# A change to a kernel

A Trainium2 kernel in Tile. Each change is traced through the code before it is run; then its result is given, and at the end why.

## The inputs

From the reference program:

~~~python
D_MODEL = 1024
BATCH = 1
SEQ = 512
DEPTH = 2
D_MIX = D_MODEL
CONV_DIM = D_MIX // 2
CONV_GROUPS = 8
CONV_WIDTH = 31
GLA_HEADS = 4
GLA_VAL_DIM = D_MIX // 2
GLA_HEAD_V = GLA_VAL_DIM // GLA_HEADS
GLA_KEY_DIM = GLA_VAL_DIM // 2
GLA_HEAD_K = GLA_KEY_DIM // GLA_HEADS
GATE_RANK = 16
GATE_TAU = 16.0
GLA_CHUNK = 64
IN_COLS = 2 * CONV_DIM + 2 * GLA_KEY_DIM + 2 * GLA_VAL_DIM + GATE_RANK
MEM_LEN = 256
X_HEADS = 4
X_HEAD_DIM = D_MODEL // X_HEADS
D_FF = int(math.ceil(8 * D_MODEL / 3 / 256) * 256)
DEEPNORM_ALPHA = (2 * DEPTH) ** 0.25
DEEPNORM_BETA = (8 * DEPTH) ** -0.25
LN_EPS = 1e-5
kernel_name = "hybrid_conv_gla_deepnorm_trunk"
_drawn_inputs = setup_inputs
def setup_inputs(seed: int = 0) -> dict:
    key = jax.random.key(seed)
    ks = jax.random.split(key, 24)
    nrm = lambda k, shape, scale: jax.random.normal(k, shape, jnp.float32) * scale
    gain = lambda k, shape: 1.0 + nrm(k, shape, 0.02)
    L = DEPTH
    return {
        "x": nrm(ks[0], (BATCH, SEQ, D_MODEL), 1.0),
        "mem": nrm(ks[1], (BATCH, MEM_LEN, D_MODEL), 1.0),
        "ln0_g": gain(ks[2], (D_MODEL,)),
        "ln0_b": nrm(ks[3], (D_MODEL,), 0.02),
        "w_in": nrm(ks[4], (L, D_MODEL, IN_COLS), D_MODEL ** -0.5),
        "w_a2": nrm(ks[5], (L, GATE_RANK, GLA_KEY_DIM), GATE_RANK ** -0.5),
        "b_a": nrm(ks[6], (L, GLA_KEY_DIM), 0.01),
        "conv_w": nrm(ks[7], (L, CONV_WIDTH, CONV_DIM), CONV_WIDTH ** -0.5),
        "conv_b": nrm(ks[8], (L, CONV_DIM), 0.02),
        "conv_ln_g": gain(ks[9], (L, CONV_DIM)),
        "conv_ln_b": nrm(ks[10], (L, CONV_DIM), 0.02),
        "gla_norm_g": gain(ks[11], (L, GLA_HEAD_V)),
        "w_mix_out": nrm(ks[12], (L, D_MIX, D_MODEL), DEEPNORM_BETA * D_MIX ** -0.5),
        "ln1_g": gain(ks[13], (L, D_MODEL)),
        "ln1_b": nrm(ks[14], (L, D_MODEL), 0.02),
        "w_xq": nrm(ks[15], (L, D_MODEL, D_MODEL), D_MODEL ** -0.5),
        "w_xkv": jnp.concatenate([
            nrm(ks[16], (L, D_MODEL, D_MODEL), D_MODEL ** -0.5),
            nrm(jax.random.fold_in(ks[16], 1), (L, D_MODEL, D_MODEL), DEEPNORM_BETA * D_MODEL ** -0.5)], axis=-1),
        "w_xo": nrm(ks[17], (L, D_MODEL, D_MODEL), DEEPNORM_BETA * D_MODEL ** -0.5),
        "ln2_g": gain(ks[18], (L, D_MODEL)),
        "ln2_b": nrm(ks[19], (L, D_MODEL), 0.02),
        "w_ffn_in": nrm(ks[20], (L, D_MODEL, 2 * D_FF), D_MODEL ** -0.5),
        "w_ffn_out": nrm(ks[21], (L, D_FF, D_MODEL), DEEPNORM_BETA * D_FF ** -0.5),
        "ln3_g": gain(ks[22], (L, D_MODEL)),
        "ln3_b": nrm(ks[23], (L, D_MODEL), 0.02),
    }
def setup_inputs(seed=0):
    import zlib
    import numpy as np
    out = dict(_drawn_inputs(seed))
    spreads = {}
    factors = {'b_a': 8.0, 'conv_b': 6.678, 'conv_ln_g': 24.45, 'conv_ln_b': 24.628, 'gla_norm_g': 21.96}
    for name, (base, spread) in spreads.items():
        noise = np.random.default_rng([zlib.crc32(name.encode()), seed]).standard_normal(out[name].shape)
        drawn = base * np.exp(spread * noise) if base else spread * noise
        out[name] = __import__('jax').numpy.asarray(drawn.astype(out[name].dtype))
    for name, factor in factors.items():
        out[name] = (out[name] * factor).astype(out[name].dtype)
    return out
~~~

## The kernel

This version passes the check below. Parts that the changes do not touch are left out, as marked.

~~~python
from contextlib import ExitStack
import numpy as np
import concourse.bacc as _bacc
import concourse.bass as bass
import concourse.tile as _tile
from concourse import mybir
from concourse._compat import with_exitstack
from concourse.bass_utils import run_bass_kernel_spmd
from concourse.masks import make_identity
F32 = mybir.dt.float32
F32R = mybir.dt.float32r
I32 = mybir.dt.int32
U8 = mybir.dt.uint8
AF = mybir.ActivationFunctionType
ALU = mybir.AluOpType
AX = mybir.AxisListType
P = 128
T = 512
D = 1024
L = 2
NT = T // P
NK = D // P
CD = 512
CW = 31
DFF = 2816
MEM = 256
CH = 64
RANK = 16
NCH = T // CH
XH = 4
ALPHA = (2 * L) ** 0.25
EPS = 1e-5
TAU = 16.0
QSCALE = 0.125
XSCALE = 1.0 / 16.0
RING = 4
NBLK = 15
RAW = 4
TMP = 4
EVB = 6
HP = 1500
NR = CW + 5
VS = (256.0 / 3.0) ** 2
BANKS = {"acc": 4, "tr": 2, "cv": 2}
@with_exitstack
def trunk(ctx: ExitStack, tc, a, out):
    nc = tc.nc
    PE, ACT, DVE, POOL = nc.tensor, nc.scalar, nc.vector, nc.gpsimd
    const = ctx.enter_context(tc.tile_pool(name="const", bufs=1))
    lay = ctx.enter_context(tc.tile_pool(name="lay", bufs=1))
    small = ctx.enter_context(tc.tile_pool(name="small", bufs=4))
    tmp = ctx.enter_context(tc.tile_pool(name="tmp", bufs=TMP))
    evp = ctx.enter_context(tc.tile_pool(name="evp", bufs=EVB))
    stage = ctx.enter_context(tc.tile_pool(name="stage", bufs=RAW))
    quad = ctx.enter_context(tc.tile_pool(name="quad", bufs=4))
    ring = ctx.enter_context(tc.tile_pool(name="ring", bufs=RING))
    blk = ctx.enter_context(tc.tile_pool(name="blk", bufs=NBLK))
    psum = ctx.enter_context(tc.tile_pool(name="psum", bufs=2, space=bass.MemoryType.PSUM))
    def f(ap):
        return ap.bitcast(F32)
    def bank(name, tag="acc"):
        return psum.tile([P, 512], F32, tag=tag, name=name, bufs=BANKS[tag])
    def block(shape, dt, name):
        return blk.tile(shape, dt, tag="b", name=name)
    def quarter(shape, name):
        return quad.tile(shape, F32, tag="s", name=name)
    ident = const.tile([P, P], F32, name="ident")
    make_identity(nc, ident)
    causal = const.tile([P, CH], U8, name="causal")
    causal_f = const.tile([P, CH], F32, name="causal_f")
    POOL.memset(causal_f, 1.0)
    for i in range(2):
        POOL.affine_select(
            out=causal_f[i * CH:(i + 1) * CH], in_=causal_f[i * CH:(i + 1) * CH], pattern=[[1, CH]], base=0,
            channel_multiplier=-1, compare_op=ALU.is_ge, fill=0.0,
        )
    DVE.tensor_copy(causal, causal_f)
    reset = const.tile([P, T], F32, name="reset")
    DVE.memset(reset, 1.0)
    DVE.memset(reset[:, 0::CH], 0.0)
    junk = const.tile([P, P], F32, name="junk")
    h = [const.tile([P, D], F32, name=f"h{i}") for i in range(NT)]
    def split(hi, lo, src, eng=DVE):
        ACT.activation(hi, src, AF.Copy)
        eng.tensor_sub(lo, src, f(hi))
    wlo = [[POOL, DVE], 0]
    def wlo_engines(*engs):
        wlo[0], wlo[1] = engs, 0
    def wlo_next():
        e = wlo[0][wlo[1] % len(wlo[0])]
        wlo[1] += 1
        return e
    def new_hT(name):
        return [[block([P, 4, T], F32R, f"hT{j}{i}_{name}") for i in range(2)] for j in range(2)]
    def mov_hT(hT):
        return lambda kt: (hT[0][kt // 4][:, kt % 4, :], hT[1][kt // 4][:, kt % 4, :])
    def wchunk(src, nk, ncol, name, resident=False):
        raw = stage.tile([P, 1024], F32, tag="raw", name=f"raw_{name}")
        rv = raw.rearrange("p (k c) -> p k c", k=nk)
        nc.sync.dma_start(rv, src.rearrange("(k p) c -> p k c", p=P))
        if resident:
            w = block([P, 2, 1024], F32R, f"w_{name}")
        else:
            w = ring.tile([P, 2, 1024], F32R, tag="w", name=f"w_{name}")
        split(w[:, 0, :], w[:, 1, :], raw, wlo_next())
        return (
            w[:, 0, :].rearrange("p (k c) -> p k c", k=nk),
            w[:, 1, :].rearrange("p (k c) -> p k c", k=nk),
        )
    def mm3(o, lh, ll, rh, rl, start, stop):
        PE.matmul(o, lh, rh, start=start, stop=False)
        PE.matmul(o, lh, rl, start=False, stop=False)
        PE.matmul(o, ll, rh, start=False, stop=stop)
    def rstd_of(v, n, name):
        y = small.tile([P, n], F32, tag=f"ny{n}", name=f"y_{name}")
        t = small.tile([P, n], F32, tag=f"nt{n}", name=f"t_{name}")
        s = small.tile([P, n], F32, tag=f"ns{n}", name=f"s_{name}")
        DVE.tensor_scalar(y.bitcast(I32), v.bitcast(I32), -0.5, 1597463007.0 - 2.0 ** 31, ALU.mult, ALU.add)
        def vyy():
            if n > 1:
                DVE.tensor_mul(t, y, v)
                DVE.tensor_mul(t, t, y)
            else:
                DVE.scalar_tensor_tensor(t, y, v, y, ALU.mult, ALU.mult)
# ... lines 125 to 130 left out
    def bcast_row(dst, src_row, n, q):
        q.dma_start(dst, src_row.unsqueeze(0).to_broadcast([P, n]))
    def load_gb(g, b, name, q=nc.sync):
        gb = block([P, 2, D], F32, f"gb_{name}")
        bcast_row(gb[:, 0, :], g, D, q)
        bcast_row(gb[:, 1, :], b, D, q)
        return gb
    def ln_stats(tt, name, n=2):
        return small.tile([P, n, 6], F32, tag=f"st{n}", name=f"st_{name}{tt}")
    def layer_norm(tt, st, gb, name, hT=None, store=None):
        ht = h[tt]
        mv = small.tile([P, 2], F32, tag="mv", name=f"mv_{name}{tt}")
        DVE.bn_aggr(mv, st)
        v = small.tile([P, 1], F32, tag="v", name=f"v_{name}{tt}")
        DVE.tensor_scalar(v, mv[:, 1:2], EPS, VS, ALU.add, ALU.mult)
        tail = store is not None and tt == NT - 1
        for i in range(2):
            s = slice(i * 512, (i + 1) * 512)
            DVE.scalar_tensor_tensor(
                ht[:, s], ht[:, s], mv[:, 0:1], gb[:, 0, s], ALU.subtract, ALU.mult)
        y = rstd_of(v, 1, f"{name}{tt}")
        for i in range(2):
            for c0 in range(i * 512, (i + 1) * 512, 256 if tail else 512):
                s = slice(c0, c0 + (256 if tail else 512))
                DVE.scalar_tensor_tensor(ht[:, s], ht[:, s], y, gb[:, 1, s], ALU.mult, ALU.add)
                if store is not None:
                    (nc.scalar if c0 % 512 else nc.sync).dma_start(store[:, s], ht[:, s])
            if hT is None:
                continue
            pt = bank(f"lt_{name}{tt}_{i}", tag="tr")
            for k in range(4):
                c = (i * 4 + k) * P
                PE.transpose(pt[:, k * P:(k + 1) * P], ht[:, c:c + P], ident)
            pv = pt.rearrange("p (k t) -> p k t", k=4)
            if callable(hT):
                hT(i, tt, pv)
                continue
            ts_ = slice(tt * P, (tt + 1) * P)
            split(hT[0][i][:, :, ts_], hT[1][i][:, :, ts_], pv)
    def proj_feat(w, mov, specs, name, n=T, halves=False):
        work = []
        for si, (c0, ncol, evac) in enumerate(specs):
# ... lines 173 to 176 left out
            work.append((kk, wcs, banks, evac))
        parts = [(0, n // 2), (n // 2, n)] if halves else [(0, n)]
        for t0, t1 in parts:
            for kk, wcs, banks, evac in work:
                for ci, (wh, wl) in enumerate(wcs):
                    for m, bk in enumerate(banks):
                        ms = slice(m * P, (m + 1) * P)
                        for k in range(kk):
                            kt = ci * kk + k
                            mh, ml = mov(kt)
                            mm3(bk[:, t0:t1], wh[:, k, ms], wl[:, k, ms], mh[:, t0:t1],
                                ml[:, t0:t1], kt == 0, kt == NK - 1)
                if t1 == n:
                    with tc.high_priority(offset=HP):
                        for m, bk in enumerate(banks):
                            evac(m, bk[:, :n])
    def proj_tok(w, mov, c0, evac, name, groups=((0, 1), (2, 3))):
        wcs = [wchunk(w[ci * 2 * P:(ci + 1) * 2 * P, c0:c0 + 512], 2, 512, f"{name}{ci}") for ci in range(4)]
        for grp in groups:
            banks = {tt: bank(f"pt_{name}_{tt}") for tt in grp}
            for ci, (wh, wl) in enumerate(wcs):
                for tt in grp:
                    tsl = slice(tt * P, (tt + 1) * P)
                    for k in range(2):
                        kt = ci * 2 + k
                        mh, ml = mov(kt)
                        mm3(banks[tt], mh[:, tsl], ml[:, tsl], wh[:, k, :], wl[:, k, :],
                            kt == 0, kt == NK - 1)
            with tc.high_priority(offset=HP):
                for tt in grp:
                    evac(tt, banks[tt])
            yield
    def run(gen):
        for _ in gen:
            pass
    def out_proj(w, stat, name, scale, norm=None, fin=False):
        nk = len(stat)
        wcs = [wchunk(w[k * P:(k + 1) * P, :], 1, D, f"{name}{k}", resident=k >= RING) for k in range(nk)]
        for tt in range(NT):
            tsl = slice(tt * P, (tt + 1) * P)
            last = tt == NT - 1
            cols = ((0, 512), (512, 768), (768, D)) if last and fin else ((0, 512), (512, D))
            bks = [bank(f"po_{name}_{tt}_{c}") for c in range(len(cols))]
            order = [(k, c) for c in range(len(cols)) for k in range(nk)] if last else \
                [(k, c) for k in range(nk) for c in range(len(cols))]
            for k, c in order:
                wh, wl = wcs[k]
                cs = slice(*cols[c])
                mm3(bks[c][:, :cols[c][1] - cols[c][0]], stat[k][0][:, tsl], stat[k][1][:, tsl],
                    wh[:, 0, cs], wl[:, 0, cs], k == 0, k == nk - 1)
            sw = 256 if last and fin else 512
            st = ln_stats(tt, name, D // sw) if norm is not None else None
            for c, (c0, c1) in enumerate(cols):
                DVE.scalar_tensor_tensor(h[tt][:, c0:c1], h[tt][:, c0:c1], scale, bks[c][:, :c1 - c0],
                                         ALU.mult, ALU.add)
                if norm is not None:
                    for x0 in range(c0, c1, sw):
                        DVE.bn_stats(st[:, x0 // sw, :], h[tt][:, x0:x0 + sw])
            if norm is not None:
                norm(tt, st)
    def add_into(dst, src):
        POOL.dma_start(dst, src, accum_op=ALU.add)
    class Quads:
        def __init__(self, name):
            self.name = name
            self.b = {(i, t): block([P, 2, 4, 256], F32R, f"B{i}{t}_{name}") for t in range(2) for i in range(2)}
            self.raw = {n: quarter([P, 4, 256], f"q{n}_{name}") for n in ("11", "21", "12")}
            self.d = {n: block([P, 2, 4, 256], F32R, f"{n}_{name}") for n in ("T3", "T1", "T2", "T4")}
            self.late = []
        def split_t(self, n, src, s, neg=False):
            hi, lo = self.d[n][:, 0, :, s], self.d[n][:, 1, :, s]
            if neg:
                ACT.activation(hi, src, AF.Copy, scale=-1.0)
                DVE.scalar_tensor_tensor(lo, src, -1.0, f(hi), ALU.mult, ALU.subtract)
            else:
                split(hi, lo, src)
        def take(self, i, tt, pv):
            s = slice((tt % 2) * P, (tt % 2 + 1) * P)
            b = self.b[i, tt // 2]
            r11, r21, r12 = (self.raw[n][:, :, s] for n in ("11", "21", "12"))
            split(b[:, 0, :, s], b[:, 1, :, s], pv)
            if tt < 2:
                ACT.activation((r11, r21)[i], pv, AF.Copy)
            elif i == 0:
                ACT.activation(r12, pv, AF.Copy)
                DVE.tensor_sub(r11, r11, pv)
                self.split_t("T1", r11, s)
            else:
                DVE.tensor_add(r11, r11, pv)
                DVE.tensor_sub(r12, pv, r12)
                def rest():
                    DVE.tensor_sub(r21, r11, r21)
                    self.split_t("T3", r12, s)
                    self.split_t("T2", r11, s, neg=True)
                    self.split_t("T4", r21, s)
                self.late.append(rest)
        def combine(self):
            for rest in self.late:
                rest()
            self.t = [self.d[n] for n in ("T3", "T1", "T2", "T4")]
    def load_quarter(w, kh, c0, name, raw=None):
        if raw is None:
            raw = stage.tile([P, 1024], F32, tag="raw", name=f"raw_{name}")
        nc.sync.dma_start(raw.rearrange("p (k c) -> p k c", k=4),
                          w[kh * 512:(kh + 1) * 512, c0:c0 + 256].rearrange("(k p) c -> p k c", p=P))
        return raw
    def split_quarter(raw, name):
        w = ring.tile([P, 2, 4, 256], F32R, tag="w", name=f"w_{name}")
        flat = w.rearrange("p j k c -> p j (k c)")
        split(flat[:, 0], flat[:, 1], raw)
        return w
    def swiglu_plain(w, q, j, ph, pl, name):
        ws = [[split_quarter(load_quarter(w, kh, c0, f"g{c0}{kh}_{name}"), f"g{c0}{kh}_{name}") for kh in range(2)]
              for c0 in (j * P, DFF + j * P)]
        banks = [[bank(f"pp_f{j}{g}{m}_{name}") for m in range(2)] for g in range(2)]
        for t in range(2):
            for g in range(2):
                for kh in range(2):
                    for m in range(2):
                        ms = slice(m * P, (m + 1) * P)
                        for k in range(4):
                            mm3(banks[g][m][:, t * 256:(t + 1) * 256], ws[g][kh][:, 0, k, ms], ws[g][kh][:, 1, k, ms],
                                q.b[kh, t][:, 0, k, :], q.b[kh, t][:, 1, k, :],
                                kh == 0 and k == 0, kh == 1 and k == 3)
        out = []
        with tc.high_priority(offset=HP):
            for m in range(2):
                sg = tmp.tile([P, T], F32, tag="t", name=f"sg{j}{m}_{name}")
                ACT.activation(sg, banks[0][m], AF.Silu)
                DVE.tensor_mul(sg, sg, banks[1][m])
                split(ph[:, m, :], pl[:, m, :], sg)
                out.append((ph[:, m, :], pl[:, m, :]))
        return out
    def swiglu_seven(w, q, j, ph, pl, i0, name):
        n = lambda s: f"{s}{j}_{name}"
        cg, cu = j * P, DFF + j * P
        s1, s2, s3 = (quarter([P, 1024], n(f"s{i}")) for i in range(1, 4))
        r11 = load_quarter(w, 0, cg, n("a11"))
        load_quarter(w, 0, cu, n("s1"), s1)
        r22 = load_quarter(w, 1, cu, n("a22"))
        r12 = load_quarter(w, 1, cg, n("a12"))
        w1 = split_quarter(r11, n("a11"))
        DVE.tensor_add(s3, s1, r11)
        add_into(s1, r22)
        DVE.tensor_add(s2, s1, r11)
        w7 = split_quarter(s3, n("s3"))
        w6 = split_quarter(s2, n("s2"))
        add_into(s2, r12)
        w2 = split_quarter(r12, n("a12"))
        w5 = split_quarter(s1, n("s1"))
        w3 = split_quarter(s2, n("s4"))
        w4 = split_quarter(r22, n("a22"))
        t3, t1, t2, t4 = q.t
        def product(wq, b, banks, start, stop):
            for m in range(2):
                ms = slice(m * P, (m + 1) * P)
                for k in range(4):
                    wh, wl, bh, bl = wq[:, 0, k, ms], wq[:, 1, k, ms], b[:, 0, k, :], b[:, 1, k, :]
                    o = banks[m][:, :256]
                    PE.matmul(o, wh, bh, start=start and k == 0, stop=False, skip_group_check=True)
                    PE.matmul(o, wh, bl, start=False, stop=False, skip_group_check=True)
                    PE.matmul(o, wl, bh, start=False, stop=stop and k == 3, skip_group_check=True)
        def banks_of(s, tag):
            return [bank(n(f"{s}{m}"), tag=tag) for m in range(2)]
        def two(pool, cols, tag, s):
            return [pool.tile([P, cols], F32, tag=tag, name=n(f"{s}{m}")) for m in range(2)]
        def copies(s):
            x = two(evp, 256, "e", s)
            for m in range(2):
                ACT.activation(x[m], X[m][:, lo], AF.Copy)
            return x
        lo, hi = slice(0, 256), slice(256, 512)
        X = banks_of("fx", "acc")
        product(w1, q.b[0, 0], X, True, False)
        with tc.high_priority(offset=HP):
            x = copies("x")
        W = banks_of("fw", "cv")
        product(w7, t3, W, True, False)
        product(w6, t2, X, False, False)
        with tc.high_priority(offset=HP):
            u2 = copies("u2")
        Y = banks_of("fy", "tr")
        product(w2, q.b[1, 0], Y, True, True)
        with tc.high_priority(offset=HP):
            sg = two(tmp, T, "t", "sg")
            for m in range(2):
                DVE.tensor_add(sg[m][:, lo], Y[m][:, lo], x[m])
                ACT.activation(sg[m][:, lo], sg[m][:, lo], AF.Silu)
        product(w5, t1, X, False, False)
        with tc.high_priority(offset=HP):
            u4 = copies("u4")
            uu = two(tmp, T, "t", "uu")
            for m in range(2):
                DVE.tensor_add(uu[m][:, hi], W[m][:, lo], u4[m])
        product(w3, q.b[1, 1], X, False, True)
        with tc.high_priority(offset=HP):
            for m in range(2):
                ACT.activation(sg[m][:, hi], X[m][:, lo], AF.Silu)
        product(w4, t4, W, False, True)
        out = []
        with tc.high_priority(offset=HP):
            for m in range(2):
                DVE.tensor_add(uu[m][:, lo], W[m][:, lo], u2[m])
            for m in range(2):
                DVE.scalar_tensor_tensor(sg[m], sg[m], -1.0, uu[m], ALU.mult, ALU.mult)
                split(ph[:, i0 + m, :], pl[:, i0 + m, :], sg[m])
                out.append((ph[:, i0 + m, :], pl[:, i0 + m, :]))
        return out
    def mem_T(name):
        mT = [block([P, NK, MEM], F32R, f"mT{j}_{name}") for j in range(2)]
        mraws = block([P, 2, D], F32, f"mem_{name}")
        for mt in range(2):
            nc.sync.dma_start(mraws[:, mt, :], a["mem"][0, mt * P:(mt + 1) * P, :])
        for mt in range(2):
            mraw = mraws[:, mt, :]
            for i in range(2):
                pt = bank(f"mt{mt}{i}_{name}", tag="tr")
                for k in range(4):
                    PE.transpose(pt[:, k * P:(k + 1) * P], mraw[:, (i * 4 + k) * P:(i * 4 + k + 1) * P], ident)
                ks, ms_ = slice(i * 4, i * 4 + 4), slice(mt * P, (mt + 1) * P)
                split(mT[0][:, ks, ms_], mT[1][:, ks, ms_], pt.rearrange("p (k t) -> p k t", k=4))
        return lambda kt: (mT[0][:, kt, :], mT[1][:, kt, :])
    def new_K(l):
        return [block([P, NK, MEM], F32R, f"KT{j}_{l}") for j in range(2)]
    def mem_K(l, mT, KT, pr):
        proj_feat(a["w_xkv"][l], mT,
                  [(pr * 256, 256, lambda m, ps: split(KT[0][:, pr * 2 + m, :], KT[1][:, pr * 2 + m, :], ps))],
                  f"xk{pr}_{l}", n=MEM)
    def new_V(l):
        return [block([P, 2, D], F32R, f"V{j}_{l}") for j in range(2)]
    def mem_V(l, mT, V, c):
        cs = slice(c * 512, (c + 1) * 512)
        run(proj_tok(a["w_xkv"][l], mT, D + c * 512,
                     lambda mt, ps: split(V[0][:, mt, cs], V[1][:, mt, cs], ps), f"xv{c}_{l}", groups=((0, 1),)))
    def load_x(*tts):
        for tt in tts:
            nc.sync.dma_start(h[tt], a["x"][0, tt * P:(tt + 1) * P, :])
    lnrow = const.tile([2 * NK, P], F32, name="lnrow")
# ... lines 415 to 417 left out
    pl = bank("lncol_ps", tag="tr")
    PE.transpose(pl[:, :2 * NK], lnrow, ident[:2 * NK, :2 * NK])
    lncol = const.tile([P, 2 * NK], F32, name="lncol")
    DVE.tensor_copy(lncol, pl[:, :2 * NK])
    KT = new_K(0)
# ... lines 423 to 429 left out
    with tc.high_priority(offset=HP):
        for tt in range(NT):
# ... lines 432 to 434 left out
            mv = small.tile([P, 2], F32, tag="mv", name=f"mv_ln0{tt}")
            DVE.bn_aggr(mv, st)
            v0 = small.tile([P, 1], F32, tag="v", name=f"v_ln0{tt}")
            DVE.tensor_scalar(v0, mv[:, 1:2], EPS, VS, ALU.add, ALU.mult)
            y0 = rstd_of(v0, 1, f"ln0{tt}")
            b0 = small.tile([P, 1], F32, tag="b0", name=f"b_ln0{tt}")
            DVE.scalar_tensor_tensor(b0, mv[:, 0:1], -1.0, y0, ALU.mult, ALU.mult)
            ACT.activation(h[tt], h[tt], AF.Identity, scale=y0, bias=b0)
        for k in range(NK):
# ... lines 444 to 446 left out
            xf = tmp.tile([P, T], F32, tag="t", name=f"xf{k}")
            ACT.activation(xf, pt, AF.Identity, scale=lncol[:, k:k + 1], bias=lncol[:, NK + k:NK + k + 1])
            split(hT[0][k // 4][:, k % 4, :], hT[1][k // 4][:, k % 4, :], xf)
    def residual0():
        gb = load_gb(a["ln0_g"], a["ln0_b"], "ln0")
        for tt in range(NT):
            POOL.tensor_mul(h[tt], h[tt], gb[:, 0, :])
            POOL.tensor_add(h[tt], h[tt], gb[:, 1, :])
    w2 = lay.tile([6 * RANK, 256], F32R, name="w2")
    chan = lay.tile([P, 4, NR], F32, name="chan")
    for l in range(L):
        n_ = lambda s: f"{s}_{l}"
        w_in = a["w_in"][l]
        rows = stage.tile([NR, CD], F32, tag="raw", name=n_("rows"))
# ... lines 461 to 469 left out
        nba = lay.tile([P, 2], F32, name=n_("nba"), tag="nba")
# ... lines 471 to 482 left out
        dec = small.tile([P, 2, NCH], F32, tag="dec", name=n_("dec"), bufs=1)
        def conv_in(half):
            def ev_g(m, ps):
                ACT.activation(u[:, half * 2 + m, :], ps, AF.Sigmoid)
            def ev_a(m, ps):
                DVE.tensor_mul(u[:, half * 2 + m, :], u[:, half * 2 + m, :], ps)
            proj_feat(w_in, mov, [(CD + half * 256, 256, ev_g), (half * 256, 256, ev_a)], n_(f"c{half}"),
                      halves=half == 0 and l > 0)
        def conv_taps(half):
            cts = range(half * 2, half * 2 + 2)
            cv = {ct: bank(n_(f"cv{ct}"), tag="cv") for ct in cts}
            with tc.high_priority(offset=-100000):
                for s in range(CW):
                    for ct in cts:
# ... lines 497 to 499 left out
                        else:
                            DVE.scalar_tensor_tensor(cv[ct][:, s:], u[:, ct, :T - s], wj, cv[ct][:, s:], ALU.mult, ALU.add)
                for ct in cts:
                    ACT.activation(accs[ct // 2][:, ct % 2, :], cv[ct], AF.Copy)
        def gates():
            R2 = 2 * RANK
            wraw = stage.tile([P, 256 + NK * RANK], F32, tag="raw", name=n_("wa_raw"))
# ... lines 507 to 510 left out
            wa = tmp.tile([P, NK, 2, RANK], F32R, tag="t", name=n_("wa"))
            split(wa[:, :, 0, :], wa[:, :, 1, :], waraw)
            ACT.activation(w2, wraw[:3 * R2, :256], AF.Copy)
            DVE.tensor_sub(w2[2 * R2:], wraw[2 * R2:3 * R2, :256], f(w2[2 * R2:]))
            pal = bank(n_("al"))
            for kt in range(NK):
                for j in range(2):
                    PE.matmul(pal[:R2, :], wa[:, kt].rearrange("p j c -> p (j c)"), mov(kt)[j],
                              start=(kt == 0 and j == 0), stop=(kt == NK - 1 and j == 1))
            a_sb = tmp.tile([3 * R2, T], F32R, tag="t", name=n_("a_sb"))
            with tc.high_priority(offset=HP):
                ACT.activation(a_sb[:R2], pal[:R2], AF.Copy)
                ACT.activation(a_sb[2 * R2:], pal[:R2], AF.Copy)
                DVE.tensor_sub(a_sb[R2:2 * R2], pal[:R2], f(a_sb[:R2]))
            nl, ab, bc = qe, ke, dk[:, 1]
            for hp in range(2):
                pz = bank(n_(f"pz{hp}"), tag="tr")
                PE.matmul(pz, w2[:, hp * P:(hp + 1) * P], a_sb, start=True, stop=True)
                ACT.activation(nl[:, hp, :], pz, AF.Relu, bias=nba[:, hp:hp + 1], scale=-1.0)
                ACT.activation(ab[:, hp, :], pz, AF.Abs, bias=chan[:, hp, 34:35])
            ACT.activation(ab, ab, AF.Exp, scale=-1.0)
            ACT.activation(ab, ab, AF.Ln, bias=1.0)
            DVE.tensor_add(nl, nl, ab)
            for hp in range(2):
                DVE.tensor_tensor_scan(bc[:, hp, :], reset, nl[:, hp, :], 0.0, ALU.mult, ALU.add)
            ACT.activation(qe, bc, AF.Exp, scale=-1.0 / TAU)
            ACT.activation(ke, bc, AF.Exp, scale=1.0 / TAU)
            bcv = bc.rearrange("p h (n c) -> p (h n) c", c=CH)
            DVE.tensor_sub(kd.rearrange("p h (n c) -> p (h n) c", c=CH), bcv,
                           bcv[:, :, CH - 1:CH].to_broadcast([P, 2 * NCH, CH]))
            ACT.activation(kd, kd, AF.Exp, scale=1.0 / TAU)
            DVE.tensor_copy(dec, qe[:, :, CH - 1::CH])
        conv_in(0)
        if l > 0:
            mT = mem_T(f"{l}")
            KT = new_K(l)
# ... lines 547 to 550 left out
        def ev_q(m, ps):
            DVE.scalar_tensor_tensor(qe[:, m, :], ps, QSCALE, qe[:, m, :], ALU.mult, ALU.mult)
        def ev_k(m, ps):
            DVE.tensor_mul(ke[:, m, :], ps, ke[:, m, :])
            DVE.tensor_mul(kd[:, m, :], ps, kd[:, m, :])
        proj_feat(w_in, mov, [(1280, 256, ev_k), (1024, 256, ev_q)], n_("qk"))
        for hp in range(2):
            pt = bank(n_(f"kdt{hp}"), tag="tr")
            for tt in range(NT):
                PE.transpose(pt[:, tt * P:(tt + 1) * P], kd[:, hp, tt * P:(tt + 1) * P], ident)
            ACT.activation(kdT[:, hp].rearrange("p a b -> p (a b)"), pt, AF.Copy)
        if l == 0:
            residual0()
        v = block([P, NT, 512], F32, n_("v"))
        run(proj_tok(w_in, mov, 1536, lambda tt, ps: ACT.activation(v[:, tt, :], ps, AF.Copy), n_("v")))
        S = block([P, NCH, 2, P], F32, n_("S"))
        for g in range(2):
# ... lines 568 to 591 left out
        def conv_norm():
            for g in range(2):
                mv2 = small.tile([P, 2, 2], F32, tag="mv2", name=n_(f"mv2{g}"), bufs=2)
                v2 = small.tile([P, 2], F32, tag="v2", name=n_(f"v2{g}"), bufs=2)
                b2 = small.tile([P, 2], F32, tag="b2", name=n_(f"b2{g}"), bufs=2)
                pts = []
                for i in range(2):
# ... lines 599 to 603 left out
                    st = small.tile([P, 6], F32, tag="st1", name=n_(f"cst{tt}"))
# ... lines 605 to 615 left out
            for ct in range(4):
# ... lines 617 to 619 left out
                sl_ = tmp.tile([P, T], F32, tag="t", name=n_(f"csl{ct}"))
# ... lines 621 to 624 left out
        def ev_r(tt, ps):
            ACT.activation(gr[:, tt, :], ps, AF.Silu)
        gr = block([P, NT, 512], F32, n_("gr"))
        proj_r = proj_tok(w_in, mov, 2048, ev_r, n_("r"))
        def gla_pair(g):
# ... lines 630 to 665 left out
            ms = small.tile([P, 8], F32, tag="ms", name=n_(f"ms{g}"), bufs=2)
# ... lines 667 to 671 left out
            for ti in range(2):
                tt = g * 2 + ti
                tsl = slice(tt * P, (tt + 1) * P)
                og = tmp.tile([P, T], F32, tag="t", name=n_(f"og{tt}"))
# ... lines 676 to 686 left out
        V = new_V(l)
# ... lines 688 to 696 left out
        with tc.high_priority(offset=HP):
# ... lines 698 to 700 left out
        stat = [(cUh[:, i, :], cUl[:, i, :]) for i in range(4)] + [(cOh[:, i, :], cOl[:, i, :]) for i in range(4)]
# ... lines 702 to 707 left out
        oT = [(block([P, 4, T], F32R, n_(f"oTh{i}")), block([P, 4, T], F32R, n_(f"oTl{i}"))) for i in range(2)]
        def xq(hds, halves=False):
            qs = [block([P, 2, 2, T], F32R, n_(f"xq{hd}")) for hd in hds]
            proj_feat(w_q, mov, [(hd * 256, 256, lambda m, ps, q=q: split(q[:, 0, m, :], q[:, 1, m, :], ps))
                                 for hd, q in zip(hds, qs)], n_(f"xq{hds[0]}"), halves=halves)
            return qs
        def scores(hd, qh):
            pt_ = [bank(n_(f"pT{hd}_{m}"), tag="tr") for m in range(2)]
            for t2 in range(2):
# ... lines 717 to 724 left out
                mx = small.tile([P, 2], F32, tag="mx", name=n_(f"mx{hd}{t2}"))
                DVE.reduce_max(mx, s3, axis=AX.X)
                DVE.tensor_scalar(mx, mx, -XSCALE, None, ALU.mult)
                ssum = small.tile([P, 2], F32, tag="ss", name=n_(f"ss{hd}{t2}"))
                p_ = tmp.tile([P, 2, MEM], F32, tag="t", name=n_(f"p{hd}{t2}"))
# ... lines 730 to 733 left out
                for ti in range(2):
                    DVE.tensor_scalar(p_[:, ti, :], p_[:, ti, :], ssum[:, ti:ti + 1], None, ALU.mult)
                    tt = t2 * 2 + ti
                    for m in range(2):
                        PE.transpose(pt_[m][:, tt * P:(tt + 1) * P], p_[:, ti, m * P:(m + 1) * P], ident)
            PT = block([P, 2, 2, T], F32R, n_(f"PT{hd}"))
            for m in range(2):
                split(PT[:, 0, m, :], PT[:, 1, m, :], pt_[m])
            return PT
        def attn_out(hd, PT):
            oh, ol = oT[hd // 2]
            for e in range(2):
                po = bank(n_(f"o{hd}{e}"), tag="cv" if hd == XH - 1 else "acc")
                es = slice(hd * 256 + e * P, hd * 256 + (e + 1) * P)
                for m in range(2):
                    mm3(po, V[0][:, m, es], V[1][:, m, es], PT[:, 0, m, :], PT[:, 1, m, :], m == 0, m == 1)
                i = (hd % 2) * 2 + e
                split(oh[:, i, :], ol[:, i, :], po)
        q0, q1 = xq((0, 1), halves=True)
        pt0 = scores(0, q0)
        q2, = xq((2,))
# ... lines 755 to 761 left out
        attn_out(3, pt3)
        gb2 = load_gb(a["ln2_g"][l], a["ln2_b"][l], n_("ln2"))
        stat = [(oT[i // 4][0][:, i % 4, :], oT[i // 4][1][:, i % 4, :]) for i in range(8)]
        quads = Quads(n_("ln2"))
        out_proj(a["w_xo"][l], stat, n_("xo"), ALPHA,
                 norm=lambda tt, st: layer_norm(tt, st, gb2, n_("ln2"), quads.take))
        quads.combine()
        w_fi, w_fo = a["w_ffn_in"][l], a["w_ffn_out"][l]
        for part, (j0, nj) in enumerate(((0, 8), (8, 8), (16, 6))):
            pT = []
            for j in range(j0, j0 + nj, 2):
                if (j - j0) % 4 == 0:
                    ph = block([P, 4, T], F32R, n_(f"ph{j}"))
                    pl = block([P, 4, T], F32R, n_(f"pl{j}"))
                if j == 0:
                    pT += swiglu_plain(w_fi, quads, j, ph, pl, f"{l}")
                else:
                    pT += swiglu_seven(w_fi, quads, j, ph, pl, (j - j0) % 4, f"{l}")
            norm = None
            if part == 2:
                gb3 = load_gb(a["ln3_g"][l], a["ln3_b"][l], n_("ln3"))
                hT = new_hT(n_("ln3")) if l < L - 1 else None
                def norm(tt, st):
                    layer_norm(tt, st, gb3, n_("ln3"), hT,
                               store=out[0, tt * P:(tt + 1) * P, :] if l == L - 1 else None)
            out_proj(w_fo[j0 * P:(j0 + nj) * P, :], pT, n_(f"fo{part}"), ALPHA if part == 0 else 1.0, norm=norm,
                     fin=part == 2 and l == L - 1)
_NAMES = [
    "x", "mem", "ln0_g", "ln0_b", "w_in", "w_a2", "b_a", "conv_w", "conv_b", "conv_ln_g", "conv_ln_b",
    "gla_norm_g", "w_mix_out", "ln1_g", "ln1_b", "w_xq", "w_xkv", "w_xo", "ln2_g", "ln2_b",
    "w_ffn_in", "w_ffn_out", "ln3_g", "ln3_b",
]
def kernel(**inputs):
    arrays = {n: np.ascontiguousarray(np.asarray(inputs[n])) for n in _NAMES}
    nc = _bacc.Bacc("TRN2", target_bir_lowering=False, num_devices=1, dynamic_dma_scratch_size=1024)
    aps = {
        n: nc.dram_tensor(n, list(v.shape), mybir.dt.from_np(v.dtype), kind="ExternalInput").ap()
        for n, v in arrays.items()
    }
    o = nc.dram_tensor("out_0_dram", [1, T, D], F32, kind="ExternalOutput")
    with _tile.TileContext(nc, schedule_with_timeline_sim=True) as tc:
        trunk(tc, aps, o.ap())
    r = run_bass_kernel_spmd(nc, [arrays], core_ids=[0])
    return r.results[0]["out_0_dram"]
~~~

## The check

Each version is built for the chip and then run in the instruction-level simulator with its race detector on. The run must end, and the outputs must be finite and agree with the reference within bounds. A version can fail by a data race, a semaphore race, a deadlock, NaN or inf, wrong values, a read of memory that it has not written, or a refusal by the build. The simulator fills memory that was never written with NaN and refuses most reads of bytes that still belong to an earlier tile. Tile gives a tile its slot at its first write; tiles of one tag take their slots in the order in which the code first writes them, while other ready work may be reordered; a deadlock over slots is found when the kernel is built.

## Change 1, to the kernel above

~~~diff
--- before.py
+++ after.py
@@ -34,10 +34,10 @@
 QSCALE = 0.125
 XSCALE = 1.0 / 16.0
 RING = 4
-NBLK = 15
-RAW = 4
+NBLK = 14
+RAW = 5
 TMP = 4
-EVB = 6
+EVB = 8
 HP = 1500
 NR = CW + 5
 VS = (256.0 / 3.0) ** 2
@@ -52,7 +52,7 @@
     tmp = ctx.enter_context(tc.tile_pool(name="tmp", bufs=TMP))
     evp = ctx.enter_context(tc.tile_pool(name="evp", bufs=EVB))
     stage = ctx.enter_context(tc.tile_pool(name="stage", bufs=RAW))
-    quad = ctx.enter_context(tc.tile_pool(name="quad", bufs=4))
+    quad = ctx.enter_context(tc.tile_pool(name="quad", bufs=5))
     ring = ctx.enter_context(tc.tile_pool(name="ring", bufs=RING))
     blk = ctx.enter_context(tc.tile_pool(name="blk", bufs=NBLK))
     psum = ctx.enter_context(tc.tile_pool(name="psum", bufs=2, space=bass.MemoryType.PSUM))
@@ -75,9 +75,6 @@
             channel_multiplier=-1, compare_op=ALU.is_ge, fill=0.0,
         )
     DVE.tensor_copy(causal, causal_f)
-    reset = const.tile([P, T], F32, name="reset")
-    DVE.memset(reset, 1.0)
-    DVE.memset(reset[:, 0::CH], 0.0)
     junk = const.tile([P, P], F32, name="junk")
     h = [const.tile([P, D], F32, name=f"h{i}") for i in range(NT)]
     def split(hi, lo, src, eng=DVE):
@@ -209,9 +206,9 @@
     def run(gen):
         for _ in gen:
             pass
-    def out_proj(w, stat, name, scale, norm=None, fin=False):
+    def out_proj(w, stat, name, scale, norm=None, fin=False, nring=RING):
         nk = len(stat)
-        wcs = [wchunk(w[k * P:(k + 1) * P, :], 1, D, f"{name}{k}", resident=k >= RING) for k in range(nk)]
+        wcs = [wchunk(w[k * P:(k + 1) * P, :], 1, D, f"{name}{k}", resident=k >= nring) for k in range(nk)]
         for tt in range(NT):
             tsl = slice(tt * P, (tt + 1) * P)
             last = tt == NT - 1
@@ -239,41 +236,40 @@
     class Quads:
         def __init__(self, name):
             self.name = name
-            self.b = {(i, t): block([P, 2, 4, 256], F32R, f"B{i}{t}_{name}") for t in range(2) for i in range(2)}
+            self.b = {(i, t): block([P, 2, 4, 256], F32R, f"B{i}{t}_{name}") for i, t in ((0, 0), (1, 0), (1, 1))}
             self.raw = {n: quarter([P, 4, 256], f"q{n}_{name}") for n in ("11", "21", "12")}
-            self.d = {n: block([P, 2, 4, 256], F32R, f"{n}_{name}") for n in ("T3", "T1", "T2", "T4")}
-            self.late = []
-        def split_t(self, n, src, s, neg=False):
-            hi, lo = self.d[n][:, 0, :, s], self.d[n][:, 1, :, s]
-            if neg:
-                ACT.activation(hi, src, AF.Copy, scale=-1.0)
-                DVE.scalar_tensor_tensor(lo, src, -1.0, f(hi), ALU.mult, ALU.subtract)
-            else:
-                split(hi, lo, src)
+            self.t = [None] * 4
+        def new_t(self, i):
+            self.t[i] = block([P, 2, 4, 256], F32R, f"T{i}_{self.name}")
+            return self.t[i]
         def take(self, i, tt, pv):
             s = slice((tt % 2) * P, (tt % 2 + 1) * P)
-            b = self.b[i, tt // 2]
+            b = self.b.get((i, tt // 2))
             r11, r21, r12 = (self.raw[n][:, :, s] for n in ("11", "21", "12"))
-            split(b[:, 0, :, s], b[:, 1, :, s], pv)
+            if b is not None:
+                split(b[:, 0, :, s], b[:, 1, :, s], pv)
             if tt < 2:
                 ACT.activation((r11, r21)[i], pv, AF.Copy)
             elif i == 0:
                 ACT.activation(r12, pv, AF.Copy)
                 DVE.tensor_sub(r11, r11, pv)
-                self.split_t("T1", r11, s)
+                t1 = self.t[2] or self.new_t(2)
+                split(t1[:, 0, :, s], t1[:, 1, :, s], r11)
             else:
                 DVE.tensor_add(r11, r11, pv)
                 DVE.tensor_sub(r12, pv, r12)
-                def rest():
-                    DVE.tensor_sub(r21, r11, r21)
-                    self.split_t("T3", r12, s)
-                    self.split_t("T2", r11, s, neg=True)
-                    self.split_t("T4", r21, s)
-                self.late.append(rest)
         def combine(self):
-            for rest in self.late:
-                rest()
-            self.t = [self.d[n] for n in ("T3", "T1", "T2", "T4")]
+            t2, t4, t3 = (self.raw[n].rearrange("p k t -> p (k t)") for n in ("11", "21", "12"))
+            hi, lo = ([], [])
+            for i in (0, 1, 3):
+                d = self.new_t(i).rearrange("p j k t -> p j (k t)")
+                hi.append(d[:, 0])
+                lo.append(d[:, 1])
+            ACT.activation(hi[0], t2, AF.Copy, scale=-1.0)
+            DVE.scalar_tensor_tensor(lo[0], t2, -1.0, f(hi[0]), ALU.mult, ALU.subtract)
+            split(hi[1], lo[1], t3)
+            DVE.tensor_sub(t4, t2, t4)
+            split(hi[2], lo[2], t4)
     def load_quarter(w, kh, c0, name, raw=None):
         if raw is None:
             raw = stage.tile([P, 1024], F32, tag="raw", name=f"raw_{name}")
@@ -285,48 +281,10 @@
         flat = w.rearrange("p j k c -> p j (k c)")
         split(flat[:, 0], flat[:, 1], raw)
         return w
-    def swiglu_plain(w, q, j, ph, pl, name):
-        ws = [[split_quarter(load_quarter(w, kh, c0, f"g{c0}{kh}_{name}"), f"g{c0}{kh}_{name}") for kh in range(2)]
-              for c0 in (j * P, DFF + j * P)]
-        banks = [[bank(f"pp_f{j}{g}{m}_{name}") for m in range(2)] for g in range(2)]
-        for t in range(2):
-            for g in range(2):
-                for kh in range(2):
-                    for m in range(2):
-                        ms = slice(m * P, (m + 1) * P)
-                        for k in range(4):
-                            mm3(banks[g][m][:, t * 256:(t + 1) * 256], ws[g][kh][:, 0, k, ms], ws[g][kh][:, 1, k, ms],
-                                q.b[kh, t][:, 0, k, :], q.b[kh, t][:, 1, k, :],
-                                kh == 0 and k == 0, kh == 1 and k == 3)
-        out = []
-        with tc.high_priority(offset=HP):
-            for m in range(2):
-                sg = tmp.tile([P, T], F32, tag="t", name=f"sg{j}{m}_{name}")
-                ACT.activation(sg, banks[0][m], AF.Silu)
-                DVE.tensor_mul(sg, sg, banks[1][m])
-                split(ph[:, m, :], pl[:, m, :], sg)
-                out.append((ph[:, m, :], pl[:, m, :]))
-        return out
-    def swiglu_seven(w, q, j, ph, pl, i0, name):
+    def swiglu_pair(w, q, j, pT, early, name):
         n = lambda s: f"{s}{j}_{name}"
         cg, cu = j * P, DFF + j * P
-        s1, s2, s3 = (quarter([P, 1024], n(f"s{i}")) for i in range(1, 4))
-        r11 = load_quarter(w, 0, cg, n("a11"))
-        load_quarter(w, 0, cu, n("s1"), s1)
-        r22 = load_quarter(w, 1, cu, n("a22"))
-        r12 = load_quarter(w, 1, cg, n("a12"))
-        w1 = split_quarter(r11, n("a11"))
-        DVE.tensor_add(s3, s1, r11)
-        add_into(s1, r22)
-        DVE.tensor_add(s2, s1, r11)
-        w7 = split_quarter(s3, n("s3"))
-        w6 = split_quarter(s2, n("s2"))
-        add_into(s2, r12)
-        w2 = split_quarter(r12, n("a12"))
-        w5 = split_quarter(s1, n("s1"))
-        w3 = split_quarter(s2, n("s4"))
-        w4 = split_quarter(r22, n("a22"))
-        t3, t1, t2, t4 = q.t
+        lo, hi = slice(0, 256), slice(256, 512)
         def product(wq, b, banks, start, stop):
             for m in range(2):
                 ms = slice(m * P, (m + 1) * P)
@@ -345,23 +303,40 @@
             for m in range(2):
                 ACT.activation(x[m], X[m][:, lo], AF.Copy)
             return x
-        lo, hi = slice(0, 256), slice(256, 512)
+        r11 = load_quarter(w, 0, cg, n("a11"))
+        r12 = load_quarter(w, 1, cg, n("a12"))
+        w1 = split_quarter(r11, n("a11"))
+        w2 = split_quarter(r12, n("a12"))
         X = banks_of("fx", "acc")
         product(w1, q.b[0, 0], X, True, False)
         with tc.high_priority(offset=HP):
             x = copies("x")
-        W = banks_of("fw", "cv")
-        product(w7, t3, W, True, False)
+        Y = banks_of("fy", "cv" if early else "tr")
+        product(w2, q.b[1, 0], Y, True, True)
+        with tc.high_priority(offset=HP):
+            glo = two(evp, 256, "e", "g")
+            for m in range(2):
+                DVE.tensor_add(glo[m], Y[m][:, lo], x[m])
+                ACT.activation(glo[m], glo[m], AF.Silu)
+        yield
+        t2, t3, t1, t4 = q.t
+        s1, s2 = (quarter([P, 1024], n(f"s{i}")) for i in range(1, 3))
+        load_quarter(w, 0, cu, n("s1"), s1)
+        r22 = load_quarter(w, 1, cu, n("a22"))
+        DVE.tensor_add(r11, s1, r11)
+        DVE.tensor_add(s2, r11, r22)
+        add_into(s1, r22)
+        w6 = split_quarter(s2, n("s2"))
+        add_into(r12, s2)
+        w7 = split_quarter(r11, n("s3"))
+        w5 = split_quarter(s1, n("s1"))
+        w3 = split_quarter(r12, n("s4"))
+        w4 = split_quarter(r22, n("a22"))
         product(w6, t2, X, False, False)
         with tc.high_priority(offset=HP):
             u2 = copies("u2")
-        Y = banks_of("fy", "tr")
-        product(w2, q.b[1, 0], Y, True, True)
-        with tc.high_priority(offset=HP):
-            sg = two(tmp, T, "t", "sg")
-            for m in range(2):
-                DVE.tensor_add(sg[m][:, lo], Y[m][:, lo], x[m])
-                ACT.activation(sg[m][:, lo], sg[m][:, lo], AF.Silu)
+        W = banks_of("fw", "cv")
+        product(w7, t3, W, True, False)
         product(w5, t1, X, False, False)
         with tc.high_priority(offset=HP):
             u4 = copies("u4")
@@ -370,18 +345,19 @@
                 DVE.tensor_add(uu[m][:, hi], W[m][:, lo], u4[m])
         product(w3, q.b[1, 1], X, False, True)
         with tc.high_priority(offset=HP):
+            sg = two(tmp, T, "t", "sg")
             for m in range(2):
                 ACT.activation(sg[m][:, hi], X[m][:, lo], AF.Silu)
         product(w4, t4, W, False, True)
-        out = []
+        ph, pl = pT
         with tc.high_priority(offset=HP):
             for m in range(2):
                 DVE.tensor_add(uu[m][:, lo], W[m][:, lo], u2[m])
             for m in range(2):
-                DVE.scalar_tensor_tensor(sg[m], sg[m], -1.0, uu[m], ALU.mult, ALU.mult)
-                split(ph[:, i0 + m, :], pl[:, i0 + m, :], sg[m])
-                out.append((ph[:, i0 + m, :], pl[:, i0 + m, :]))
-        return out
+                for s, g in ((lo, glo[m]), (hi, sg[m][:, hi])):
+                    DVE.scalar_tensor_tensor(sg[m][:, s], g, -1.0, uu[m][:, s], ALU.mult, ALU.mult)
+                split(ph[:, m, :], pl[:, m, :], sg[m])
+        yield
     def mem_T(name):
         mT = [block([P, NK, MEM], F32R, f"mT{j}_{name}") for j in range(2)]
         mraws = block([P, 2, D], F32, f"mem_{name}")
@@ -531,6 +507,9 @@
             ACT.activation(ab, ab, AF.Exp, scale=-1.0)
             ACT.activation(ab, ab, AF.Ln, bias=1.0)
             DVE.tensor_add(nl, nl, ab)
+            reset = tmp.tile([P, T], F32, tag="t", name=n_("reset"))
+            POOL.memset(reset, 1.0)
+            POOL.memset(reset[:, 0::CH], 0.0)
             for hp in range(2):
                 DVE.tensor_tensor_scan(bc[:, hp, :], reset, nl[:, hp, :], 0.0, ALU.mult, ALU.add)
             ACT.activation(qe, bc, AF.Exp, scale=-1.0 / TAU)
@@ -765,27 +744,30 @@
         quads = Quads(n_("ln2"))
         out_proj(a["w_xo"][l], stat, n_("xo"), ALPHA,
                  norm=lambda tt, st: layer_norm(tt, st, gb2, n_("ln2"), quads.take))
-        quads.combine()
         w_fi, w_fo = a["w_ffn_in"][l], a["w_ffn_out"][l]
-        for part, (j0, nj) in enumerate(((0, 8), (8, 8), (16, 6))):
-            pT = []
+        for part, (j0, nj) in enumerate(((0, 4), (4, 6), (10, 6), (16, 6))):
+            pT, pairs = [], []
             for j in range(j0, j0 + nj, 2):
-                if (j - j0) % 4 == 0:
-                    ph = block([P, 4, T], F32R, n_(f"ph{j}"))
-                    pl = block([P, 4, T], F32R, n_(f"pl{j}"))
-                if j == 0:
-                    pT += swiglu_plain(w_fi, quads, j, ph, pl, f"{l}")
-                else:
-                    pT += swiglu_seven(w_fi, quads, j, ph, pl, (j - j0) % 4, f"{l}")
+                p = block([P, 2, 2, T], F32R, n_(f"p{j}"))
+                pairs.append(swiglu_pair(w_fi, quads, j, (p[:, 0], p[:, 1]), part == 0, f"{l}"))
+                pT += [(p[:, 0, m, :], p[:, 1, m, :]) for m in range(2)]
+            if part == 0:
+                next(pairs[0])
+                next(pairs[1])
+                quads.combine()
+            for pair in pairs:
+                for _ in pair:
+                    pass
             norm = None
-            if part == 2:
+            if part == 3:
                 gb3 = load_gb(a["ln3_g"][l], a["ln3_b"][l], n_("ln3"))
                 hT = new_hT(n_("ln3")) if l < L - 1 else None
                 def norm(tt, st):
                     layer_norm(tt, st, gb3, n_("ln3"), hT,
                                store=out[0, tt * P:(tt + 1) * P, :] if l == L - 1 else None)
             out_proj(w_fo[j0 * P:(j0 + nj) * P, :], pT, n_(f"fo{part}"), ALPHA if part == 0 else 1.0, norm=norm,
-                     fin=part == 2 and l == L - 1)
+                     fin=part == 3 and l == L - 1,
+                     nring=2 if part == 3 and l < L - 1 else RING)
 _NAMES = [
     "x", "mem", "ln0_g", "ln0_b", "w_in", "w_a2", "b_a", "conv_w", "conv_b", "conv_ln_g", "conv_ln_b",
     "gla_norm_g", "w_mix_out", "ln1_g", "ln1_b", "w_xq", "w_xkv", "w_xo", "ln2_g", "ln2_b",
~~~

### Trace

1. The diff, in order.
   - Constants: `NBLK` 15→14, `RAW` 4→5, `EVB` 6→8; `quad` bufs 4→5.
   - `reset` leaves `const` and becomes a `tmp` tile, tag "t", filled by POOL in `gates`.
   - `out_proj` gains `nring`.
   - `Quads`: three B blocks, T1 written in `take`, T2/T3/T4 in `combine`.
   - `swiglu_plain` is removed. `swiglu_seven` becomes the generator `swiglu_pair`, with r11 and r12 reused in place and `glo` in `evp`.
   - The driver has four parts (4, 6, 6, 6), one `p` block per pair, and `nring=2` for part 3 of layer 0.

2. Space per partition. A block `[P,2,1024]` is 8192 bytes, so blk changes by -8192. Raw adds 4096, two evp tiles of 256 floats add 2048, one quad tile adds 4096, and `reset` removes 2048. The sum is 0. The moved `reset` uses a 2048-byte slot of tag "t", the size that `tmp.tile([P, T], ...)` already has. Space does not move.

3. `reset`. `POOL.memset(reset, 1.0)` and `POOL.memset(reset[:, 0::CH], 0.0)` come before both scans. Is the second memset ordered after the first? The first memset writes all of `reset`, the columns `0::CH` included, so their bytes overlap; Tile tracks the overlap and adds the wait. Neither touches PSUM. In tag "t" the printed order is `wa`, `a_sb`, `reset`; `wa` dies at the `pal` matmuls, `a_sb` at `pz`. Three of four slots suffice.

4. Quads data. For tt=0,1, r11 holds B11 and r21 holds B21. For tt=2,3 with i=0, r12=B12, r11=B11-B12, and T1 is split. With i=1, r11=B11-B12+B22 and r12=B22-B12. `self.t[2] or self.new_t(2)` makes T1 at tt=2 and reuses it at tt=3, so both 128-column halves are written; a tile object defines no printed truth rule that would make it false. Then `combine` writes T2=-r11 at index 0, T3=r12 at index 1, T4=r11-r21 at index 3. `t2, t3, t1, t4 = q.t` reads in that index order. Is r21 overwritten before a use? `tensor_sub(t4, t2, t4)` is its only later writer, and `split(hi[2], lo[2], t4)` follows. The block (0,1) is absent; the printed readers are `q.b[0, 0]`, `q.b[1, 0]` and `q.b[1, 1]`, and `take` guards with `b is not None`.

5. Weights. With G0=r11, G1=r12, U0=s1, U1=r22: r11 becomes U0+G0, s2=U0+G0+U1, s1=U0+U1, r12=G1+s2. Before the change s3=U0+G0, s2=U0+U1+G0, s1=U0+U1, s4=s2+G1. They are the same sums. `w1` is split from r11 and `w2` from r12 before either is overwritten, and Tile tracks those reads. `add_into(s1, r22)` follows the DVE read of s1, and `w5` is split after it. `add_into(r12, s2)` is an accumulating DMA from gpsimd, which the Trainium skill's DMA page requires.

6. Products. X takes P1 then P6, giving u2; then P5, giving u4; then P3. W takes P7; `uu[hi]=W+u4`; then P4 and `uu[lo]=W+u2`. That yields up-hi=U2+P7+P5 and up-lo=U2+P7+P4, both negated and undone by the -1.0. Y=P2, `glo=Silu(Y+x)`. In the final loop sg lo is written from glo and sg hi in place, so `split` reads a full sg. Each bank's first matmul has start, one per bank. The Trainium skill's PSUM page allows a synchronised mid-group read; here Tile orders the ACT copies against the next matmuls.

7. Is a T tile read before it exists in part 0? `next(pairs[0])` and `next(pairs[1])` stop at the first `yield`, before `q.t` is unpacked; `combine` runs next. No `with tc.high_priority` spans a yield.

8. Slots for the two early pairs.
   - acc: fx of pair 0 (2) and pair 1 (2) make 4 of 4, held until their second halves; no acc bank is first written between.
   - cv: Y of pair 0, Y of pair 1, then W of pair 0. Each Y is freed by its `tensor_add`.
   - raw: r11 and r12 twice is 4, then pair 0's r22 is the fifth. Pair 1's r22 waits for a raw of pair 0, freed by the w7, w3 and w4 splits.
   - ring: w1, w2, w1, w2 is 4; their products need only B00 and B10. Then w6, w7, w5, w3, and w4 takes w6's slot after the w6 product.
   - evp: x, g, x, g is 8; u2 and u4 of pair 0 take the x slots. Live then: 4 glo, 2 u2, 2 u4 = 8.
   - quad: three raws plus s1 and s2 is 5; pair 1's wait on `combine` or pair 0.
   - tmp: uu 2 and sg 2 is 4, freed at the pair's end.

9. Blocks, limit 14.
   - xo: oT 4, resident weights 4 (k=4..7), gb2 1, B 3, T1 1: 13.
   - After xo: T 4 and B 3 make 7; p 2 makes 9; fo0 has nk=4 and no resident block.
   - Part 1: 7+3, with 2 resident: 12, even 14 if part 0's p linger.
   - Part 2: the same 12 once fo1 is done. New p tiles may wait for the preceding out_proj, which needs only earlier tiles.
   - Part 3, layer 0: the last pair frees the quads; p 3, gb3 1, resident 4, hT 4: 12. Layer 1: p 3, gb3 1, resident 2: 6.

   Does the old 15 agree? Old fo0: 7 quads (B01 freed after the plain pair), 4 ph/pl, 4 resident = 15. The old FFN peak equalled the old limit, and the new one is lower.

10. The mixer's block peak rests partly on left-out lines (the allocations around `qe`, `dk`, `accs`, the calls near `V`, `gla_pair`, `conv_norm`). Visible long-lived ones are hT 4, KT 2, mT 2, V 2, then v, S and gr. The total cannot be formed, so 14 there is a residual risk of deadlock.

11. Driver. `p[:, 0]` is `[P,2,T]`, and `ph[:, m, :]` receives the split; stat entries `p[:, 0, m, :]` match 2, 3, 3, 3 pairs: nk=4, 6, 6, 6, and rows j0*P to (j0+nj)*P cover 22 tiles of 128 = 2816. `ALPHA` applies at part 0 only; norm, `fin` and store are moved to part 3.

12. Forecast. The riskiest new access is the in-place reuse of r11 and r12 across the yield, closed by the splits `w1 = split_quarter(r11, ...)` and `w2 = split_quarter(r12, ...)` ahead of the writes, and by five raw slots against five live raws. No fault follows from the printed lines; if one exists, the likeliest is a slot deadlock in the mixer's unseen blocks at 14. A pass is expected.

Verdict before the run: it passes the check (chance of passing: 77 in 100).

### Result

The version passed the check. It also gave the right result on a Trainium2 chip.

## Why change 1 passed

A near version deadlocked:

~~~text
DeadlockException: Deadlock detected!
Tile uu00_0_3651 (needed by I-3653, InstTensorTensor from kernel.py::338) is waiting for a slot of tag 't' of pool 'tmp' (bufs=4); all of that tag's slots are held by sg00_0_3451, sg02_0_3527, sg10_0_3452, sg12_0_3528.
Tile fw02_0_3762 (needed by I-3764, InstMatmult from kernel.py::287) is waiting for a slot of tag 'cv' of pool 'psum' (bufs=2); all of that tag's slots are held by fw00_0_3597, fw10_0_3598.
Tile u402_0_3812 (needed by I-3814, InstActivation from kernel.py::297) is waiting for a slot of tag 'e' of pool 'evp' (bufs=6); all of that tag's slots are held by u200_0_3593, u202_0_3758, u210_0_3594, u212_0_3759, u400_0_3647, u410_0_3648.
[cut]
~~~

From that version to this one (the hunks that bear on the fault; 7 others are left out):

~~~diff
--- before.py
+++ after.py
@@ -35,8 +35,8 @@
 XSCALE = 1.0 / 16.0
 RING = 4
-NBLK = 15
-RAW = 4
+NBLK = 14
+RAW = 5
 TMP = 4
-EVB = 6
+EVB = 8
 HP = 1500
 NR = CW + 5
@@ -310,19 +315,21 @@
         product(w2, q.b[1, 0], Y, True, True)
         with tc.high_priority(offset=HP):
-            sg = two(tmp, T, "t", "sg")
+            glo = two(evp, 256, "e", "g")
             for m in range(2):
-                DVE.tensor_add(sg[m][:, lo], Y[m][:, lo], x[m])
-                ACT.activation(sg[m][:, lo], sg[m][:, lo], AF.Silu)
+                DVE.tensor_add(glo[m], Y[m][:, lo], x[m])
+                ACT.activation(glo[m], glo[m], AF.Silu)
         yield
         t2, t3, t1, t4 = q.t
+        s1, s2 = (quarter([P, 1024], n(f"s{i}")) for i in range(1, 3))
+        load_quarter(w, 0, cu, n("s1"), s1)
         r22 = load_quarter(w, 1, cu, n("a22"))
-        DVE.tensor_add(s3, s1, r11)
-        DVE.tensor_add(s2, s3, r22)
+        DVE.tensor_add(r11, s1, r11)
+        DVE.tensor_add(s2, r11, r22)
         add_into(s1, r22)
         w6 = split_quarter(s2, n("s2"))
-        add_into(s2, r12)
-        w7 = split_quarter(s3, n("s3"))
+        add_into(r12, s2)
+        w7 = split_quarter(r11, n("s3"))
         w5 = split_quarter(s1, n("s1"))
-        w3 = split_quarter(s2, n("s4"))
+        w3 = split_quarter(r12, n("s4"))
         w4 = split_quarter(r22, n("a22"))
         product(w6, t2, X, False, False)
@@ -339,4 +346,5 @@
         product(w3, q.b[1, 1], X, False, True)
         with tc.high_priority(offset=HP):
+            sg = two(tmp, T, "t", "sg")
             for m in range(2):
                 ACT.activation(sg[m][:, hi], X[m][:, lo], AF.Silu)
@@ -347,5 +355,6 @@
                 DVE.tensor_add(uu[m][:, lo], W[m][:, lo], u2[m])
             for m in range(2):
-                DVE.scalar_tensor_tensor(sg[m], sg[m], -1.0, uu[m], ALU.mult, ALU.mult)
+                for s, g in ((lo, glo[m]), (hi, sg[m][:, hi])):
+                    DVE.scalar_tensor_tensor(sg[m][:, s], g, -1.0, uu[m][:, s], ALU.mult, ALU.mult)
                 split(ph[:, m, :], pl[:, m, :], sg[m])
         yield
~~~

The place most likely to break was the pair of generators held open across `yield` in part 0. `next(pairs[0])` and `next(pairs[1])` both run before either second half, so whatever the first half allocates and the second half still needs is held twice.

The near version put the gate half in `sg = two(tmp, T, "t", "sg")` before the `yield`. Two pairs then own all four slots of tag 't'. The message says just that: `uu00_0_3651` waits while `sg00`, `sg02`, `sg10` and `sg12` hold 'tmp' (bufs=4). `uu` is needed to finish a pair, and `sg` is freed only at its end. The waits on `fw02` and `u402` are likely consequences of that stall.

In this version `glo = two(evp, 256, "e", "g")` carries the gate half across the `yield`, and `sg` is made after the `product(w3, q.b[1, 1], X, False, True)` line. In the second half tag 't' then needs two `uu` and two `sg`, four of four. `EVB` = 8 covers four `glo` plus two `u2` and two `u4`, since the `x` slots are free after `DVE.tensor_add(glo[m], Y[m][:, lo], x[m])`. The rule, that a tile waits for a free slot of its tag, comes from the message and the statement of the check. It is a build-time rule.

The trace in hindsight. Step 8 decided it: it counts evp at eight and tmp at four with both pairs open. Step 12 names the in-place reuse of r11 and r12 as riskiest; the near run points to tag 't' instead, which step 8 had closed.

Step 9 holds at "The old FFN peak equalled the old limit, and the new one is lower": old parts 0 and 1 each held 7 quads, 4 ph/pl and 4 resident, 15, while its largest new figure, 14 in part 1, is lower than 15, though equal to the new limit.

Step 10 rested on left-out lines; the pass settles its doubt about the mixer at 14 blocks.

To carry over. When a generator is paused with several instances open, count per tag the tiles each holds at the pause plus those the first resumed instance needs live at the same time to finish, and compare with that tag's bufs.
